# A change to a kernel

A Trainium2 kernel in raw Bass. Each change is traced through the code before it is run; then its result is given, and at the end why.

## The inputs

From the reference program:

~~~python
D_MODEL = 1024
BATCH = 1
SEQ = 1024
DEPTH = 1
GRID_W = 64
CTX_LEN = 256
EPS = 1e-6
CONV_CH = 256
CONV_WIDTH = 31
GDN_HEADS = 4
GDN_DK = 64
GDN_DV = 64
GDN_WIDTH = GDN_HEADS * GDN_DV
GDN_QKV = 2 * GDN_HEADS * GDN_DK + GDN_WIDTH
SHORT_CONV = 5
GDN_CHUNK = 64
HEAD_DIM = 64
ATTN_Q_HEADS = 8
ATTN_KV_HEADS = 2
ATTN_GROUP = ATTN_Q_HEADS // ATTN_KV_HEADS
ATTN_WIDTH = ATTN_Q_HEADS * HEAD_DIM
Q_BLOCK = 128
ROPE_THETA = 10000.0
MIX_WIDTH = CONV_CH + GDN_WIDTH + ATTN_WIDTH
N_GROUPS = 4
EXPERTS_PER_GROUP = 8
N_EXPERTS = N_GROUPS * EXPERTS_PER_GROUP
TOP_K = 2
D_EXPERT = 512
MOE_BLOCK = 128
IN_SIZES = (GDN_QKV, 2 * GDN_HEADS, 2 * GDN_HEADS,
            ATTN_KV_HEADS * HEAD_DIM, ATTN_KV_HEADS * HEAD_DIM,
            CONV_CH, CONV_CH, GDN_WIDTH, ATTN_WIDTH)
CTX_STATE_COLS = GDN_QKV + 4 * GDN_HEADS + 2 * ATTN_KV_HEADS * HEAD_DIM
D_IN = CTX_STATE_COLS + 2 * CONV_CH + GDN_WIDTH + ATTN_WIDTH
kernel_name = "hybrid_conv_deltanet_gqa_hmoe_dit"
~~~

The reference program's inputs, by name, type and shape:

~~~text
x: float32 [1, 1024, 1024]
c: float32 [1, 1024]
ctx: float32 [1, 256, 1024]
c_ctx: float32 [1024]
mod_w: float32 [1, 1024, 6144]
mod_b: float32 [1, 6144]
norm1_g: float32 [1, 1024]
norm2_g: float32 [1, 1024]
w_in: float32 [1, 1024, 2320]
conv_dw_w: float32 [1, 31, 256]
conv_dw_b: float32 [1, 256]
conv_ln_g: float32 [1, 256]
conv_ln_b: float32 [1, 256]
conv_pw_w: float32 [1, 256, 256]
conv_pw_b: float32 [1, 256]
gdn_conv_w: float32 [1, 5, 768]
gdn_a_log: float32 [1, 2, 4]
gdn_dt_bias: float32 [1, 2, 4]
gdn_norm_g: float32 [1, 64]
attn_q_norm_g: float32 [1, 64]
attn_k_norm_g: float32 [1, 64]
w_out: float32 [1, 1024, 1024]
router_group_w: float32 [1, 1024, 4]
router_group_b: float32 [1, 4]
router_expert_w: float32 [1, 1024, 32]
router_expert_b: float32 [1, 32]
expert_w_gate: float32 [1, 32, 1024, 512]
expert_w_up: float32 [1, 32, 1024, 512]
expert_w_down: float32 [1, 32, 512, 1024]
final_norm_g: float32 [1024]
~~~

## The kernel

This version passes the check below. Parts that the changes do not touch are left out, as marked.

~~~python
from contextlib import ExitStack
import concourse.bass as bass
from concourse import mybir
F32 = mybir.dt.float32
F32R = mybir.dt.float32r
I32 = mybir.dt.int32
U32 = mybir.dt.uint32
ALU = mybir.AluOpType
ACT = mybir.ActivationFunctionType
AX = mybir.AxisListType
P = 128
D = 1024
KT = D // P
L, LC = 1024, 256
NT, NCT = L // P, LC // P
TA = NT + NCT
TOK = L + LC
# ... lines 18 to 21 left out
NE, NG, EPG, FE = 32, 4, 8, 512
# ... lines 23 to 25 left out
def constants():
# ... lines 27 to 34 left out
    cst = np.concatenate([np.asarray(m, np.float32) for m in wide_masks + narrow], axis=1)
    row = np.repeat(np.arange(L // 64), 64).astype(np.float32)
    col = (np.arange(L) % 64).astype(np.float32)
    inv = (10000.0 ** (-np.arange(16, dtype=np.float32) / 16)).astype(np.float32)
    ang = np.stack([row[:, None] * inv, col[:, None] * inv], axis=1)
    cos = np.cos(ang).astype(np.float32)
    sin = np.sin(ang).astype(np.float32)
    ctab = np.stack([cos, cos], axis=2).reshape(L, 64)
    stab = np.stack([-sin, sin], axis=2).reshape(L, 64)
    rope = np.concatenate([ctab, stab], axis=1).astype(np.float32)
# ... lines 45 to 47 left out
def trunk(nc, x, c, ctx_in, c_ctx, mod_w, mod_b, norm1_g, norm2_g, w_in,
# ... lines 49 to 51 left out
          expert_w_gate, expert_w_up, expert_w_down, final_norm_g, cst, rope, out):
    ctx = ExitStack()
    with ctx:
        live = []
        def sem(name):
            live.append(nc.alloc_semaphore(name))
            return live[-1]
# ... lines 59 to 66 left out
        psum = ctx.enter_context(nc.psum_tensor("psum", [P, 8, 512], F32))
        def at(kb, *dims, dt=F32):
            n = 1
            for d in dims:
                n *= d
            o = int(kb * 256)
            v = arena[:, o:o + n] if o < CUT else small[:, o - CUT:o - CUT + n]
            if dt != F32:
                v = v.bitcast(dt)
            if len(dims) == 2:
                v = v.rearrange("p (a b) -> p a b", a=dims[0])
            elif len(dims) == 3:
                v = v.rearrange("p (a b c) -> p a b c", a=dims[0], b=dims[1])
            elif len(dims) == 4:
                v = v.rearrange("p (a b c d) -> p a b c d", a=dims[0], b=dims[1], c=dims[2])
            return v
# ... lines 83 to 94 left out
        def drow(v, n=P):
            return v.flatten().partition_broadcast(n)
# ... lines 97 to 103 left out
        cvg = at(186.25, 2, L + CW - 1)
# ... lines 105 to 115 left out
        epst = at(o + .5, 1)
        ropet, cacc, kn = at(149, NT, P), at(131, 2, L), at(51, TA, KVH, HD)
        ktmp, qtmp = at(56, TA, KVH, HD), [at(59, QH, HD), at(61, QH, HD)]
        sqc, lstd = at(141, 2, 2, 512), [at(141, 512), at(145, 512)]
        mean_w, ones = at(63, P), at(63.5, HD)
        ssh, rsh, eps_h = at(88.5, 96), at(89, 96), at(89.5, 2)
        wtap_r = at(186.25 + 15 / 256, 1024)
        sacc = at(201, 1284)
        dwT, gwT = at(206.125, 2, CW), at(206.375, 6, SW)
        ccol = at(206.5, 4, 2)
# ... lines 126 to 132 stand in the diff
        s_w12, s_w12b, s_wkv, s_w3, s_modb = sem("s_w12"), sem("s_w12b"), sem("s_wkv"), sem("s_w3"), sem("s_modb")
        s_ring = [sem(f"s_ring{i}") for i in range(3)]
        s_pads, s_cs = sem("s_pads"), sem("s_cs")
        s_slice, s_modrow, s_cols, s_colv = sem("s_slice"), sem("s_modrow"), sem("s_cols"), sem("s_colv")
        s_gates = sem("s_gates")
        s_ssq, s_std, s_rstd, s_xn = sem("s_ssq"), sem("s_std"), sem("s_rstd"), sem("s_xn")
        s_pj, s_pja, s_pjd = sem("s_pj"), sem("s_pja"), sem("s_pjd")
        s_tap, s_tapt, s_tapv, s_col, s_gain, s_rope = (sem("s_" + n) for n in ("tap", "tapt", "tapv", "col", "gain", "rope"))
        s_pad2, s_sc, s_silu, s_conv = (sem("s_" + n) for n in ("pad2", "sc", "silu", "conv"))
        s_kv, s_ssk, s_stdk, s_kn = (sem("s_" + n) for n in ("kv", "ssk", "stdk", "kn"))
        s_sqp, s_ssq2, s_std2, s_rec, s_vq, s_pq = (sem("s_" + n) for n in ("sqp", "ssq2", "std2", "rec", "vq", "pq"))
        s_ones, s_mean, s_xc, s_sqc, s_var, s_lstd, s_lrec, s_ln, s_hc = (
            sem("s_" + n) for n in ("ones", "mean", "xc", "sqc", "var", "lstd", "lrec", "ln", "hc"))
        qn = qtok.rearrange("p t (h d) -> p t h d", d=HD)
        idr = at_r("ident_r", 88, P)
        attnT, convT = at(17, 4, L), at(33, 2, L)
        zero_one = at(154.625, 2)
        kTh = at_r("kTh", 64, KVH, TOK)
        kTl = at_r("kTl", 74, KVH, TOK)
        pT = at(90, 8, 512)
        acc = at(106, 2, 2, 512)
        inv = at(14, 512)
        q_hl = [at_r(f"q_hl{i}", kb, 4, P) for i, kb in enumerate((84, 86, 57, 55))]
# ... lines 156 to 167 stand in the diff
        s2_pwm, s2_out, s2_ev = sem("s2_pwm"), sem("s2_out"), sem("s2_ev")
        SPLIT_DVE = 2
        JOBS, PAIRS = 2 * QH, QH
        KTL = TA
        KCH = [(0, 512), (512, 512), (1024, 256)]
        MISC = 3
        GROUPS = [(0, 2), (2, 4), (6, 4)]
# ... lines 175 to 200 left out
        def evac_jobs(eng, me, n0, n1):
            for n in range(n0, n1):
# ... lines 203 to 210 left out
                if kind == "xT":
                    a0, na = GROUPS[i]
                    w = 1 if i == 0 else 0
                    dst, src = hT[:, j, a0 * P:(a0 + na) * P], b[:, 0:na * P]
                    if e == "A":
                        nc.scalar.activation(dst, src, ACT.Identity, bias=colB1[:, j, w:w + 1],
                                             scale=colA1[:, j, w:w + 1]).then_inc(done, 1)
                    else:
                        nc.vector.tensor_scalar(dst, src, colA1[:, j, w:w + 1], colB1[:, j, w:w + 1],
# ... lines 220 to 231 left out
                if kind == "qkv":
                    t0, nt = CHUNKS[j]
                    o = 2 + t0 + (4 if j else 0)
                    dst, src = qkvT[:, i, o:o + nt], b[:, 0:nt]
                elif kind == "kv":
                    nc.scalar.activation(ab[:, i, :], b[:, 0:16], ACT.Copy)
                    dst, src = kvtok[:, i, :], b[:, 16:272]
# ... lines 239 to 241 left out
                elif kind == "q":
# ... lines 243 to 245 left out
                    dst, src = qtok[:, i, :], b
                if e == "A":
                    nc.scalar.activation(dst, src, ACT.Copy).then_inc(done, 1)
                else:
                    nc.vector.tensor_copy(dst, src).then_inc(done, 1)
# ... lines 251 to 270 left out
        def conformer_step():
# ... lines 272 to 277 left out
            if j == 0:
                nc.vector.wait_ge(s_pjd, evacuated(27 + 4 * m, "D"))
                ins = nc.vector.tensor_scalar(cacc[:, m, :], cvg[:, m, 0:L], dwT[:, m, 0:1], ccol[:, 0, m:m + 1],
                                              ALU.mult, ALU.add)
            else:
                ins = nc.vector.scalar_tensor_tensor(cacc[:, m, :], cvg[:, m, j:j + L], dwT[:, m, j:j + 1],
# ... lines 284 to 286 left out
        def split_queries(eng, e, n, hi, split, before_):
            hh, h = divmod(n, QH)
            src, dst = qn[:, hh * 4:hh * 4 + 4, h, :], q_hl[n % 4]
            if n >= 4:
                eng.wait_ge(s2_row, n - 3)
            e.tensor_copy(dst[:, :, 0:64], src).then_inc(hi, 1)
            eng.wait_ge(hi, before_ + 1)
            e.tensor_tensor(dst[:, :, 64:128], src, dst[:, :, 0:64], ALU.subtract).then_inc(split, 1)
# ... lines 295 to 307 left out
        def queries(act, n):
# ... lines 309 to 311 left out
            nc.scalar.activation(qT2[n % 4], psum[:, MISC, :], ACT.Copy).then_inc(s2_qt, 1)
# ... lines 313 to 337 left out
        def row_out(act, n):
# ... lines 339 to 341 left out
            nc.scalar.activation(qTm[n % 4], psum[:, MISC, :], ACT.Copy).then_inc(s2_rowv, 1)
# ... lines 343 to 395 left out
        def _(pool):
            nc.gpsimd.memset(eps_h[:, 0:1], EPS)
            nc.gpsimd.memset(eps_h[:, 1:2], 64 * EPS)
            nc.gpsimd.memset(epst, EPS).then_inc(s_pads, 1)
            pool.wait_ge(s_tapt, 1)
            for v in (cvg[:, :, 0:15], cvg[:, :, 15 + L:30 + L]):
# ... lines 402 to 437 left out
        def _(act):
# ... lines 439 to 441 left out
            for a in range(TA):
# ... lines 443 to 447 left out
                if a in (1, 5, 9):
# ... lines 449 to 451 left out
                    nc.scalar.activation(rstd[:, a0:a0 + na], ssq[:, a0:a0 + na], ACT.Sqrt, bias=epst,
# ... lines 453 to 467 left out
            nc.scalar.activation(idr, ident, ACT.Copy).then_inc(s2_idr, 1)
            act.wait_ge(s_ssk, 1)
            nc.scalar.activation(ssh[:, 64:84], ssh[:, 64:84], ACT.Sqrt, bias=eps_h[:, 0:1], scale=1.0 / HD).then_inc(s_stdk, 1)
            def keys_out(g0):
                for g in range(g0, g0 + 3):
# ... lines 473 to 475 left out
                    nc.scalar.activation(kTh[:, v, o:o + w], psum[:, g % 3, 0:w], ACT.Copy).then_inc(s2_ktv, 1)
            for t in range(NT):
# ... lines 478 to 480 left out
                nc.scalar.activation(v, v, ACT.Sqrt, bias=eps_h[:, 1:2], scale=1.0).then_inc(s_std2, 1)
                if t == 0:
                    for hh in range(2):
                        act.wait_ge(s_var, hh + 1)
                        nc.scalar.activation(lstd[hh], psum[:, 2 * hh, :], ACT.Sqrt, bias=eps_h[:, 0:1]).then_inc(s_lstd, 1)
# ... lines 486 to 488 left out
            for m in range(2):
                nc.scalar.activation(cacc[:, m], cacc[:, m], ACT.Silu,
                                     bias=ccol[:, 2, m:m + 1], scale=ccol[:, 1, m:m + 1]).then_inc(s_hc, 1)
# ... lines 492 to 774 left out
        front.close()
        middle = ExitStack()
        b2 = middle.enter_context(nc.Block())
        def heads_of(p):
            return 2 * p, 2 * p + 1
        def order2(p, j, b):
            return 2 * KTL * p + 4 * (j // 2) + 2 * b + j % 2
# ... lines 782 to 795 stand in the diff
                        k = 2 * (KTL - 3) * p + 2 * (j - 3) + b
                        pool.wait_ge(s2_exp, order2(p, j, b) + 1)
                        if j == 3:
                            pool.wait_ge(s2_first, 2 * p + b + 1)
                        else:
                            pool.wait_ge(s2_add, k - 1)
                        nc.gpsimd.tensor_tensor(acc[:, p % 2, b], acc[:, p % 2, b], pT[:, order2(p, j, b) % 8], ALU.add
# ... lines 803 to 848 left out
        def _(act):
# ... lines 850 to 860 left out
            def raw_out(p):
                hh, m = divmod(p, QH // 2)
                act.wait_ge(s2_pv, KTL * (p + 1))
                nc.scalar.activation(attnT[:, m, hh * 512:(hh + 1) * 512], psum[:, 7, :], ACT.Copy).then_inc(s2_ev, 1)
            for p in range(PAIRS):
                more = p + 1 < PAIRS
                for jj in range(KTL // 2):
# ... lines 868 to 880 left out
                    if p < 4 and jj == 4:
                        m, hh = p % 2, p // 2
                        act.wait_ge(s2_pwm, p + 1)
                        nc.scalar.activation(convT[:, m, hh * 512:(hh + 1) * 512], psum[:, MISC, :], ACT.Identity,
                                             bias=ccol[:, 3, m:m + 1]).then_inc(s2_out, 1)
# ... lines 886 to 889 left out
        def _(pe):
# ... lines 891 to 932 left out
            pe.wait_ge(s2_pw, 16)
# ... lines 934 to 1013 left out
        gdnT = at(57, 2, L)
        low_h = nc.dram_tensor("low_blocks", (TA, P, 512), F32)
        inv_h = nc.dram_tensor("inverse_blocks", (2, 8, TA, 8 * 256), F32)
# ... lines 1017 to 1022 left out
        early_dram = nc.dram_tensor("early_out", (L, 512), F32).ap()
        third = ExitStack()
        b3 = third.enter_context(nc.Block())
        def sems(names):
            return (sem("s3_" + n) for n in names.split())
# ... lines 1028 to 1033 left out
        s3_dlow, s3_dinc, s3_G, s3_Q, s3_L, s3_PT = sems("dlow dinc G Q L PT")
        s3_low = [sem("s3_low0"), sem("s3_low1")]
        s3_sys, s3_base, s3_back, s3_inv = ([sem(f"s3_{n}{g}") for g in range(2)] for n in ("sys", "base", "back", "inv"))
# ... lines 1037 to 1039 left out
        s3_est = [sem("s3_est0"), sem("s3_est1")]
# ... lines 1041 to 1065 left out
        def inverse_in(eng, g, n):
            s0, ns = SLOTS[g]
            v = (XT_all, X_all)[n]
            for m in range(8):
                rows = bass.AP(inv_h, ((n * 8 + m) * TA + 2 * s0) * 8 * 256, [[16, 16], [256, 16 * ns], [1, 16]])
# ... lines 1071 to 1074 left out
        def _(sp):
# ... lines 1076 to 1081 left out
            def collect(t):
                g = group(t)
                sp.wait_ge(s3_low[t % 2], 16 * (t // 2 + 1))
                for n in range(8):
                    q0 = t % 2 * 64 + n * 8
                    diagonal = bass.AP(low_h, t * P * 512 + n * 16 * 512 + n % 4 * 16, [[64, 8], [512, 16], [1, 16]])
# ... lines 1088 to 1194 left out
        def _(act):
            link = [0]
            def chain(ins):
                link[0] += 1
                bump(act, s3_a, ins, link[0])
            def tokens(t):
                act.wait_ge(s3_tr, 2 * t + 1)
                nc.scalar.activation(tok[:, t, 0:2].rearrange("p a h d -> p (a h d)"), psum[:, 2 * t % 4, :], ACT.Copy
# ... lines 1203 to 1213 left out
            nc.scalar.activation(gy, gy, ACT.Ln, bias=1.0).then_inc(s3_abs, 1)
# ... lines 1215 to 1218 left out
            nc.scalar.activation(v[:, :, 0], v[:, :, 0], ACT.Sqrt, bias=e2[:, 1:2], scale=float(HD))
            nc.scalar.activation(v[:, :, 1], v[:, :, 1], ACT.Sqrt, bias=e2[:, 0:1], scale=1.0).then_inc(s3_stdn, 1)
            def transposed(t):
# ... lines 1222 to 1227 left out
                nc.scalar.activation(kqT[:, t % 2, 0:na], psum[:, 0, 0:na * P].rearrange("p (a n) -> p a n", a=na), ACT.Copy)
                nc.scalar.activation(kbT[:, t % 2], psum[:, 1, :].rearrange("p (a n) -> p a n", a=4), ACT.Copy
# ... lines 1230 to 1246 left out
            for t in range(1, TA):
                transposed(t)
                decayed(t)
                if t <= 5:
                    zeros = ident[:, 0:HD].unsqueeze(1).unsqueeze(1).broadcast_to([P, 2, 8, HD])
                    nc.scalar.activation(XT_all[:, 2 * t - 2:2 * t], zeros, ACT.Copy, scale=0.0).then_inc(s3_clear, 1)
# ... lines 1253 to 1257 left out
            def early_sums(t):
# ... lines 1259 to 1261 left out
                nc.scalar.activation(early_y[t % 2], psum[:, EARLY_BANK[t], :], ACT.Copy).then_inc(s3_ey, 1)
# ... lines 1263 to 1276 left out
            def merged(t, level):
                act.wait_ge(s3_WT, 2 * t + 1 + level)
                for c_ in range(2):
                    last = nc.scalar.activation(WT_[half(c_), t % 2], bank(4 * (t % 2) + c_)[half(c_)], ACT.Copy)
                last.then_inc(s3_WTv, 1)
            def corner(t):
                act.wait_ge(s3_R32, t + 1)
                for c_ in range(2):
                    r = slice(64 * c_ + 32, 64 * c_ + 64)
                    last = nc.scalar.activation(X_all[r, t, 4:8, 0:32], bank(4 * (t % 2) + 2 + c_)[r, 4:8, 0:32], ACT.Copy)
                last.then_inc(s3_T1, 1)
            def outputs(t):
# ... lines 1289 to 1292 left out
                for c_ in range(2):
                    last = nc.scalar.activation(wT_all[:, t, :, half(c_)], bank(b0 + c_)[:, 0:4], ACT.Copy)
                last.then_inc(s3_wv, 1)
                if lat(t):
                    act.wait_ge(s3_u, t + 1)
                    for i in range(2):
                        last = nc.scalar.activation(qgT_all[:, t - NCT, 2 * i:2 * i + 2],
                                                    psum[:, b0 + i, 256:512].rearrange("p (h n) -> p h n", h=2), ACT.Copy)
# ... lines 1301 to 1309 left out
        def _(dve):
            link = [0]
            def chain(ins):
                link[0] += 1
                bump(dve, s3_v, ins, link[0])
# ... lines 1315 to 1381 left out
            def base(g, steps):
# ... lines 1383 to 1401 left out
            for t in range(TA):
# ... lines 1403 to 1413 left out
                if t == LAST_TILE[0]:
                    base(0, range(1, 16))
# ... lines 1416 to 1440 left out
            for t in range(TA):
# ... lines 1442 to 1445 left out
                if t < 5:
                    base(1, range(1 + 3 * t, 4 + 3 * t))
        @b3.tensor
        def _(pe):
# ... lines 1450 to 1544 left out
            def blocks(b, t, lhs, rhs, which=range(8)):
                for a in which:
# ... lines 1547 to 1567 left out
            def second(t):
# ... lines 1569 to 1612 left out
            second(0)
            for t in range(TA):
# ... lines 1615 to 1618 left out
                if t + 1 < TA:
                    second(t + 1)
# ... lines 1621 to 1638 left out
        def sems4(names):
            return (sem("s4_" + n) for n in names.split())
# ... lines 1641 to 1683 left out
        def _(act):
            for i in range(4, STEPS):
                for d in range(2):
# ... lines 1687 to 1692 left out
                    nc.scalar.activation(o1s[r, i % 2].rearrange("p h n -> p (h n)"), psum[r, 4 + d, 0:256], ACT.Copy
                                         ).then_inc(s4_o1c, 1)
            act.wait_ge(s4_oss, 1)
            nc.scalar.activation(oss, oss, ACT.Sqrt, bias=epst, scale=1.0 / HD).then_inc(s4_std, 1)
            for n in range(4):
                m, hh = divmod(n, 2)
                act.wait_ge(s4_yt, n + 1)
                nc.scalar.activation(gdnT[:, m, hh * 512:(hh + 1) * 512], psum[:, n, :], ACT.Copy).then_inc(s4_yv, 1)
            for t in range(NT):
# ... lines 1702 to 1707 left out
                nc.scalar.activation(rstd[:, t:t + 1], ssq[:, t:t + 1], ACT.Sqrt, bias=epst, scale=1.0 / D
# ... lines 1709 to 1712 left out
            def chain(ins):
                link[0] += 1
                bump(dve, s4_v, ins, link[0])
# ... lines 1716 to 1849 left out
            for n in range(2 * NT):
                if n >= 4:
                    pe.wait_ge(s4_ev, n - 3)
                    pe.wait_ge(s4_early, 16)
                    sums(n)
                project(n, late_k).then_inc(s4_mm, 1)
        fourth.close()
# ... lines 1857 to 1862 stand in the diff
            return (0, P, "rank", r),
        def three_and_one(r):
            return (0, 96, "rank", r), (96, 32, "rank", 20 + r)
        def halves(r):
            return (0, 64, "rank", r), (64, 64, "rank", r + 1)
        quarters = tuple((32 * i, 32, "rank", 22 + i) for i in range(4))
        STEPS6 = [three_and_one(6), full(1), halves(12), three_and_one(7), halves(14), full(2), three_and_one(8), spill(0),
                  quarters, full(0), full(0), halves(16), three_and_one(9), halves(18), full(3), full(4),
                  three_and_one(10), halves(20), three_and_one(11), full(5)]
        NS = len(STEPS6)
        SHARED = {s for s in range(1, NS) if STEPS6[s] == STEPS6[s - 1]}
# ... lines 1874 to 1877 left out
        def first_row(s):
            _, width, kind, r = STEPS6[s][0]
            if kind == "spill":
                return LOOP_ROW + r * P
            if r == 0:
                return P if s in SHARED else 0
            return (r + 1) * P if r < 12 else (13 + (r - 12) // 2) * P if r < 22 else 18 * P
# ... lines 1885 to 1894 left out
        sel1, sel2, selS = at(169, NT, NE), at(170, NT, NE), at(171, NT, NE)
        before = at(172, NE, NT + 1)
# ... lines 1897 to 1900 left out
        rk, cap, base, diff, lim = (at(178 + .125 * i, NE) for i in range(5))
        gt, gt2, onehot = (at(179 + .125 * i, NE) for i in range(3))
        keyc, rkc, exf = at(179.5, 1), at(179.53125, 1), at(179.625, NE + 1)
        ended = at(180, NE, NE)
        blkf = at(184, NE)
        slf1, slf2 = at(184.75, NT), at(184.875, NT)
        e_row, g_row, j_row, b_row = at(186, NE), at(186.25, NE), at(186.5, 8), at(186.75, NE)
        rev_row, rev_col, e_col = at(187, NE), at(187.25, 1), at(187.3125, 1)
        rbias = at(188, NG + NE)
# ... lines 1910 to 1916 stand in the diff
        table, loop_rows, loop_mark = at(193, NB, dt=I32), at(193.5, 1, dt=I32), at(193.75, NE + 3)
        loop_zero = at(193.53125, 1, dt=I32)
        loop_y = at(193.5625, NE + 1, dt=I32)
        row_hot, blk, above = at(32, 2, NT, P), at(41, 2, NT, 2, NB), at(60.75, 2, NT, NB + 1)
# ... lines 1921 to 1928 stand in the diff
            return (sem("s5_" + n) for n in names.split())
        s5_wr, s5_early, s5_iota, s5_rows, s5_ex, s5_loop = sems5("wr early iota rows ex loop")
        s5_v, s5_t, s5_ta, s5_td = sems5("v t ta td")
        s5_lt, s5_lta, s5_ltd, s5_l, s5_le, s5_exp, s5_e2 = sems5("lt lta ltd l le exp e2")
        s5_sel, s5_rank, s5_slot, s5_ord = sems5("sel rank slot ord")
        s5_gt, s5_rk, s5_hot, s5_exf = sems5("gt rk hot exf")
        s5_xn, s5_lane, s5_tab, s5_table = sems5("xn lane tab table")
        FT = FE // P
        RING_KB = (16, 97, 113, 129, 145, 0, 32, 48, 161)
        NR = len(RING_KB)
# ... lines 1939 to 1945 stand in the diff
        done6 = {"G": s6_G, "U": s6_U, "D": s6_D}
        from6 = {"G": gw, "U": uw, "D": dw}
        order6 = []
        for s in range(NS):
            for kind, u in (("G", s), ("U", s), ("D", s - 1)):
                if u >= 0 and u not in SHARED:
                    order6 += [(kind, u, h) for h in range(WIDTH[u])]
# ... lines 1953 to 1955 left out
        LOOP_SLOT = {"G": place6["G", NS - 1, 0], "U": place6["U", NS - 1, 0], "D": place6["D", NS - 2, 0]}
        LOOP_SLOT = {kind: (slot, max(n for s_, n, _ in place6.values() if s_ == slot))
                     for kind, (slot, _, _) in LOOP_SLOT.items()}
        LAST_SLOT = len(order6) % NR, len(order6) // NR + 1, order6[-NR]
        assert LAST_SLOT[0] not in [slot for slot, _ in LOOP_SLOT.values()]
        def expert_in(sp, kind, s, h):
            slot, n, before_ = place6[kind, s, h]
            _, _, group, r = STEPS6[s][h]
            if group == "spill":
                ex = sp.value_load(spill_e[0:1, r:r + 1], min_val=0, max_val=NE - 1)
            else:
                ex = sp.value_load(exs[0:1, r:r + 1], min_val=0, max_val=NE - 1)
            if before_:
                sp.wait_ge(done6[before_[0]], last_use(before_[1]) + 1)
            sp.dma_start(ring6[slot], from6[kind][:, bass.ds(ex, 1)].rearrange("p e f -> p (e f)")).then_inc(s6_w[slot], 16)
        EARLY6 = 5
        @b5.sync
        def _(sp):
# ... lines 1974 to 1978 left out
            for t in range(NT):
                sp.dma_start(xn_dram[t * P:(t + 1) * P, :], xn[t]).then_inc(s5_xn, 16)
# ... lines 1981 to 1985 left out
        def _(pool):
# ... lines 1987 to 1992 left out
            e.memset(loop_zero, 0)
            e.memset(gpad, NEG)
            f = dict(allow_small_or_imprecise_dtypes=True)
            e.iota(e_row, [[1, NE]], base=0, channel_multiplier=0, **f)
            e.iota(g_row, [[1, NG], [0, EPG]], base=0, channel_multiplier=0, **f)
            e.iota(j_row, [[P, 8]], base=0, channel_multiplier=0, **f)
            e.iota(b_row, [[1, NE]], base=0, channel_multiplier=0, **f)
            e.iota(rev_row, [[-1, NE]], base=NE - 1, channel_multiplier=0, **f)
# ... lines 2001 to 2007 stand in the diff
            e.iota(loop_y[:, 0:1], [[0, 1]], base=first_row(NS - 1) // P, channel_multiplier=0, **f).then_inc(s5_iota, 1)
        @b5.scalar
        def _(act):
            for n in range(2 * KT):
                hh, k = divmod(n, KT)
                if k % 2 == 0:
                    act.wait_ge(s5_t, n + 1)
                    nc.scalar.activation(h2T[:, hh, k], psum[:, n % 4, :], ACT.Identity, bias=colB2[:, k:k + 1],
                                         scale=colA2[:, k:k + 1]).then_inc(s5_ta, 1)
            act.wait_ge(s5_lt, 1)
            nc.scalar.activation(lgT[0:NG + NE, 0], psum[0:NG + NE, 4, :], ACT.Copy).then_inc(s5_lta, 1)
            act.wait_ge(s5_le, 1)
            nc.scalar.activation(gexp, gexp, ACT.Exp).then_inc(s5_exp, 1)
# ... lines 2021 to 2027 stand in the diff
            nc.scalar.activation(loop_w[:, 0:1], psum[:, 4, b:b + 1], ACT.Copy).then_inc(s5_table, 1)
        @b5.vector
        def _(dve):
            e = nc.vector
            link = [0]
            def chain(ins):
                link[0] += 1
                bump(dve, s5_v, ins, link[0])
# ... lines 2036 to 2067 left out
            for m, i, f_, sel in ((m1, i1, i1f, sel1), (m2, i2, i2f, sel2)):
# ... lines 2069 to 2075 left out
                chain(e.tensor_tensor(sel, erow, f_.broadcast_to([P, NT, NE]), ALU.is_equal))
                if sel is sel1:
                    chain(e.scalar_tensor_tensor(le, sel, NEG, le, ALU.mult, ALU.add))
            m1v, m2v = m1[:, :, 0], m2[:, :, 0]
            e.tensor_tensor(e2, m2v, m1v, ALU.subtract).then_inc(s5_le, 1)
            chain(e.tensor_tensor(selS, sel1, sel2, ALU.add))
# ... lines 2082 to 2093 left out
            e.scalar_tensor_tensor(key, psum[:, 7, 256:256 + NE], float(NE), rev_row, ALU.mult, ALU.add)
            chain(e.scalar_tensor_tensor(keyc[0:NE], psum[0:NE, 7, 288:289], float(NE), rev_col[0:NE], ALU.mult, ALU.add))
# ... lines 2096 to 2103 left out
            e.tensor_scalar(base, rank, 12.0, float(P), ALU.min, ALU.mult)
            for v, (lo, hi) in zip(steps, ((0, 1), (12, 22), (22, 26), (26, NE))):
                e.tensor_scalar(v, rank, float(lo), float(hi), ALU.max, ALU.min)
            chain(e.tensor_scalar(steps[4], rank, 26.0, -1440.0, ALU.is_ge, ALU.mult))
            for v, size, below in zip(steps, (128.0, 64.0, 32.0, 128.0), (6, 12, 22, None)):
                if below:
                    e.scalar_tensor_tensor(cap, rank, float(below), cap, ALU.is_lt, ALU.add)
                else:
                    e.tensor_scalar(cap, cap, 32.0, 32.0, ALU.mult, ALU.add)
                chain(e.scalar_tensor_tensor(base, v, size, base, ALU.mult, ALU.add))
            chain(e.scalar_tensor_tensor(base, steps[4], -float(12 * 64 + 22 * 32 + 26 * P), base, ALU.add, ALU.add))
# ... lines 2115 to 2121 left out
            chain(e.tensor_tensor_scan(bend, nbs, zer, 0.0, ALU.add, ALU.add))
            chain(e.tensor_tensor(bst, bend, nbs, ALU.subtract))
            chain(e.scalar_tensor_tensor(diff, bst, float(P), cap, ALU.mult, ALU.subtract))
            chain(e.scalar_tensor_tensor(diff, diff, float(LOOP_ROW), base, ALU.add, ALU.subtract))
            def wide(row):
                return row.unsqueeze(1).broadcast_to([P, NT, NE])
            ranks = psum[:, 7, 0:NT * NE].rearrange("p (t n) -> p t n", t=NT)
            chain(e.tensor_tensor(late, ranks, wide(cap), ALU.is_ge))
# ... lines 2130 to 2139 stand in the diff
                chain(e.tensor_tensor(above[:, n], at_slot.broadcast_to([P, NT, NB + 1]),
                                      blk_edge.unsqueeze(1).broadcast_to([P, NT, NB + 1]), ALU.is_ge))
                e.tensor_tensor(blk_w[:, n], above[:, n, :, 0:NB], above[:, n, :, 1:NB + 1], ALU.subtract)
# ... lines 2143 to 2149 stand in the diff
            dve.wait_ge(s5_lane, 2)
            chain(e.tensor_tensor(ended[0:1], bend[0:1].unsqueeze(1).broadcast_to([1, NE, NE]),
                                  b_row[0:1].unsqueeze(2).broadcast_to([1, NE, NE]), ALU.is_le))
            chain(e.tensor_reduce(blkf[0:1], ended[0:1], AX.X, ALU.add))
            chain(e.tensor_scalar(blkf[0:1], blkf[0:1], float(NE - 1), None, ALU.min))
            e.tensor_copy(spill_e[0:1], blkf[0:1, 0:SPILL])
            e.tensor_copy(loop_e[0:1, 1:1 + NE - SPILL], blkf[0:1, SPILL:])
# ... lines 2157 to 2162 stand in the diff
                hh, k = divmod(n, KT)
                if n >= 4:
                    if n % 2 == 0:
                        pe.wait_ge(s5_ta, n // 2 - 1)
                    else:
                        pe.wait_ge(s5_td, n // 2 - 1)
                for t in range(4):
# ... lines 2170 to 2200 left out
            for n in range(2):
                pe.wait_ge(s5_lane, n + 1)
                for t in range(NT):
                    last = nc.tensor.matmul(psum[:, 4, 0:2 * NB], row_hot[:, n, t], blk[:, n, t].rearrange("p a b -> p (a b)"),
# ... lines 2205 to 2207 left out
        xg = at(177, D)
        xT = at(181, KT, P)
        hid, hT = at(185, FE), at(189, FT, P)
        ye = at(194.5, D)
        gate2 = at(187, 512), at(191, 512)
        sixth = ExitStack()
        b6 = sixth.enter_context(nc.Block())
# ... lines 2215 to 2226 stand in the diff
        def trips(eng):
            return eng.value_load(loop_n[0:1, 0:1], min_val=1, max_val=NE)
        def row_block(rows, b):
            if isinstance(b, int):
                return rows[b * P:(b + 1) * P, :]
            return rows.rearrange("(b p) n -> b p n", p=P)[bass.ds(b, 1)].rearrange("b p n -> (b p) n")
        def rows_of(s):
            return first_row(s) // P if isinstance(s, int) and s < NS else s + (LOOP_ROW // P + SPILL - NS)
        @b6.sync
        def _(sp):
            sp.wait_ge(s5_loop, 1)
            for s in range(NS):
# ... lines 2239 to 2244 left out
            def loop_in(kind, i, at_):
                slot = LOOP_SLOT[kind][0]
                ex = sp.value_load(loop_e[0:1, bass.ds(at_, 1)], min_val=0, max_val=NE - 1)
                sp.wait_ge(done6[kind], i + (NS if kind != "D" else NS - 1))
                sp.dma_start(ring6[slot], from6[kind][:, bass.ds(ex, 1)].rearrange("p e f -> p (e f)")
                             ).then_inc(s6_w[slot], 16)
            with sp.Fori(0, n) as i:
                loop_in("G", i, i + 1)
                loop_in("U", i, i + 1)
                loop_in("D", i, i)
            ex = sp.value_load(loop_e[0:1, bass.ds(n, 1)], min_val=0, max_val=NE - 1)
# ... lines 2256 to 2263 stand in the diff
            sp.wait_ge(s7_st, 16 * NT)
        @b6.gpsimd
        def _(pool):
            def rows_in(s):
                b = rows_of(s)
                if isinstance(b, int):
                    which = table[:, b:b + 1]
                else:
                    which = loop_rows
                    col = table[:, bass.ds(b, 1)]
# ... lines 2274 to 2301 stand in the diff
            def tokens(s):
                act.wait_ge(s6_X, s + 1)
                for k in range(4):
                    last = nc.scalar.activation(xT[:, k], psum[:, 2, k * P:(k + 1) * P], ACT.Identity,
                                                bias=colB2[:, k:k + 1], scale=colA2[:, k:k + 1])
                last.then_inc(s6_xA, 1)
            def gate(s):
                act.wait_ge(s6_G, s + 1)
                nc.scalar.activation(hid, psum[:, 0, :], ACT.Silu).then_inc(s6_sg, 1)
# ... lines 2311 to 2328 stand in the diff
            tokens(0)
            for s in range(NS):
                step(s)
# ... lines 2332 to 2338 stand in the diff
                    act.wait_ge(s7_ssq, t)
                nc.scalar.activation(sq7, x1[:, t], ACT.Square, accum_out=ssq[:, t:t + 1]).then_inc(s7_ssq, 1)
                act.wait_ge(s7_ssq, t + 1)
                nc.scalar.activation(rstd[:, t:t + 1], ssq[:, t:t + 1], ACT.Sqrt, bias=epst, scale=1.0 / D).then_inc(s7_std, 1)
        @b6.vector
        def _(dve):
            dve.wait_ge(s5_table, 2)
# ... lines 2346 to 2356 left out
            def result(s, stored):
                dve.wait_ge(s6_D, s + 1)
                if stored is not None:
                    dve.wait_ge(s6_yst, stored)
                if isinstance(s, int):
                    w = wtab[:, first_row(s) // P:first_row(s) // P + 1]
                else:
                    w = loop_w[:, bass.ds(s - (NS - 1), 1)]
                for hh in range(2):
                    last = nc.vector.scalar_tensor_tensor(ye[:, 512 * hh:512 * hh + 512], psum[:, 4 + hh, :], w, gate2[hh],
                                                          ALU.mult, ALU.mult)
                last.then_inc(s6_yD, 1)
            def step(s):
                hidden(s)
                tokens(s + 1)
                if not isinstance(s, int) or s:
                    result(s - 1, None if isinstance(s, int) and s == 1 else (s - 1) * 16)
            tokens(0)
            for s in range(NS):
                step(s)
            n = trips(dve)
            with dve.Fori(0, n) as i:
                step(i + NS)
            result(n + (NS - 1), (n + (NS - 1)) * 16)
            def rows_added(t):
                if t in POOL_SUMS:
# ... lines 2383 to 2391 stand in the diff
                    rows_added(t)
                if t:
                    u = t - 1
                    if u == 0:
                        dve.wait_ge(s7_row, 16)
                    dve.wait_ge(s7_std, u + 1)
                    nc.vector.reciprocal(rstd[:, u:u + 1], rstd[:, u:u + 1]).then_inc(s7_rstd, 1)
                    dve.wait_ge(s7_rstd, u + 1)
                    nc.vector.scalar_tensor_tensor(yo[:, u], x1[:, u], rstd[:, u:u + 1], gainF, ALU.mult, ALU.mult
                                                   ).then_inc(s7_out, 1)
        @b6.tensor
        def _(pe):
            def tokens(s):
                pe.wait_ge(s6_xg, (s + 1) * 16)
                for k in range(KT):
                    last = nc.tensor.transpose(psum[:, 2 + k // 4, (k % 4) * P:(k % 4 + 1) * P], xg[:, k::KT], ident)
# ... lines 2408 to 2417 left out
            def landed(kind, s):
                ws = []
                if isinstance(s, int) and s < NS:
                    for h, (first, width, _, _) in enumerate(STEPS6[s]):
                        slot, n, _ = place6[kind, owner(s), h]
                        pe.wait_ge(s6_w[slot], 16 * n)
                        ws.append((first, width, ring6[slot]))
                else:
                    slot, n = LOOP_SLOT[kind]
                    pe.wait_ge(s6_w[slot], (s + (n + 1 - (NS if kind != "D" else NS - 1))) * 16)
                    ws.append((0, P, ring6[slot]))
                return ws
            def gate(s):
                pe.wait_ge(s6_xA, s + 1)
                pe.wait_ge(s6_xD, s + 1)
                if not isinstance(s, int) or s:
                    pe.wait_ge(s6_sg, s)
                product(0, xT, landed("G", s), KT, slice(0, FE)).then_inc(s6_G, 1)
            def up(s):
                if not isinstance(s, int) or s:
                    pe.wait_ge(s6_h, s)
                product(1, xT, landed("U", s), KT, slice(0, FE)).then_inc(s6_U, 1)
            def down(s, ws=None):
                pe.wait_ge(s6_hT, s + 1)
                if not isinstance(s, int) or s:
                    pe.wait_ge(s6_yD, s)
# ... lines 2444 to 2446 left out
                last.then_inc(s6_D, 1)
            def hidden(s):
                pe.wait_ge(s6_h, s + 1)
                if not isinstance(s, int) or s:
# ... lines 2451 to 2462 left out
            for s in range(NS):
                step(s, s - 1 if s else None)
            n = trips(pe)
            with pe.Fori(0, n) as i:
                step(i + NS, i + (NS - 1))
            slot, count, _ = LAST_SLOT
            pe.wait_ge(s6_w[slot], 16 * count)
            down(n + (NS - 1), [(0, P, ring6[slot])])
        sixth.close()
_INS = ["x", "c", "ctx", "c_ctx", "mod_w", "mod_b", "norm1_g", "norm2_g", "w_in",
# ... lines 2473 to 2475 left out
        "expert_w_gate", "expert_w_up", "expert_w_down", "final_norm_g"]
def kernel(**inputs):
# ... lines 2478 to 2484 left out
    for name, a in named:
        arrays[f"in_{name}"] = a
        args.append(nc.dram_tensor(f"in_{name}", a.shape, mybir.dt.from_np(a.dtype), kind="ExternalInput").ap())
    out = nc.dram_tensor("out", (1, L, D), F32, kind="ExternalOutput").ap()
# ... lines 2489 to 2491 left out
~~~

## The check

Each version is built for the chip and then run in the instruction-level simulator with its race detector on. The run must end, and the outputs must be finite and agree with the reference within bounds. A version can fail by a data race, a semaphore race, a deadlock, NaN or inf, wrong values, a read of memory that it has not written, or a refusal by the build. The simulator fills memory that was never written with NaN and refuses most reads of bytes that still belong to an earlier tile.

## Change 1, to the kernel above

~~~diff
--- before.py
+++ after.py
@@ -126,7 +126,7 @@
         qgr, kgr = at(206.53125, HD), at(206.78125, HD)
         NX = 19 + NE + 5
         xn_dram = nc.dram_tensor("normed_rows", (L, D), F32).ap()
-        y_dram = nc.dram_tensor("expert_out", (NX * P, D), F32).ap()
+        y_dram = nc.dram_tensor("expert_out", (2 * L, D), F32).ap()
         gate_dram = nc.dram_tensor("gate_rows", (2, D), F32).ap()
         s_small, s_id = sem("s_small"), sem("s_id")
         s_x = [sem(f"s_x{i}") for i in range(TA)]
@@ -156,12 +156,11 @@
         qT2 = [at_r(f"qT2_{i}", kb, 512) for i, kb in enumerate((51, 139, 0, 4))]
         qTm = [at_r(f"qTm_{i}", kb, 512) for i, kb in enumerate((53, 202.5, 2, 6))]
         wpw = at(61, 2, 256)
-        zrow = at(201, 256)
         s2_kt, s2_ktv, s2_ktl, s2_zo, s2_zk, s2_zero, s2_idr = (
             sem("s2_" + n) for n in ("kt", "ktv", "ktl", "zo", "zk", "zero", "idr"))
         s2_t, s2_qt, s2_a, s2_nm, s2_row, s2_rowv = (sem("s2_" + n) for n in ("t", "qt", "a", "nm", "row", "rowv"))
         s2_hi, s2_qs, s2_hi2, s2_qs2 = sem("s2_hi"), sem("s2_qs"), sem("s2_hi2"), sem("s2_qs2")
-        s2_zrow, s2_fill, s2_pw = sem("s2_zrow"), sem("s2_fill"), sem("s2_pw")
+        s2_pw = sem("s2_pw")
         s2_st, s2_exp, s2_pv, s2_first, s2_add, s2_den, s2_rec, s2_o = (
             sem("s2_" + n) for n in ("st", "exp", "pv", "first", "add", "den", "rec", "o"))
         s2_part = sem("s2_part")
@@ -782,14 +781,9 @@
         @b2.sync
         def _(sp):
             sp.dma_start(wpw, conv_pw_w.rearrange("a (k p) n -> p (a k) n", p=P)).then_inc(s2_pw, 16)
-            sp.wait_ge(s2_zrow, 1)
-            sp.dma_start(y_dram.rearrange("(p b) (a n) -> p (b a) n", p=P, n=256),
-                         zrow.unsqueeze(1).broadcast_to([P, NX * D // 256, 256])).then_inc(s2_fill, 16)
             sp.wait_ge(s2_pw, 16)
-            sp.wait_ge(s2_fill, 16)
         @b2.gpsimd
         def _(pool):
-            nc.gpsimd.memset(zrow, 0.0).then_inc(s2_zrow, 1)
             for p in range(PAIRS):
                 for j in range(3, KTL):
                     for b in range(2):
@@ -1857,6 +1851,7 @@
         retire_semaphores()
         CAPS = [256] + [128] * 5 + [96] * 6 + [64] * 10 + [32] * 10
         SPILL = 1
+        NO_ROW = 4 * L
         def spill(j):
             return (0, P, "spill", j),
         def full(r):
@@ -1910,7 +1905,7 @@
         early, ones5 = at(190, P), at(190.5, P)
         i1f, i2f, e2, wsum = at(191.5, NT, 1), at(191.625, NT, 1), at(191.75, NT), at(191.875, NT)
         w1, w2 = at(202.5, NT), at(202.625, NT)
-        slot1, slot2 = at(202.75, NT, dt=I32), at(202.875, NT, dt=I32)
+        out_rows = at(202.75, NX, dt=I32)
         exs, loop_e, loop_n = at(203, NE, dt=I32), at(203.25, NE + 1, dt=I32), at(203.5, 1, dt=I32)
         spill_e = at(203.53125, SPILL, dt=I32)
         NB = NX
@@ -1921,8 +1916,10 @@
         blk_id, blk_w = blk[:, :, :, 0], blk[:, :, :, 1]
         NL = NB - LOOP_ROW // P - SPILL
         wtab, loop_w = at(198.5, NB), at(198.75, NL + 1)
-        blk_edge, lane_row, tok_col = at(184.25, NB + 1), at(181, P), at(185, NT, 1)
+        blk_edge, lane_row, out_col = at(184.25, NB + 1), at(181, P), at(185.5, 2, NT)
         blk_no, lane = at(185.125, 2, NT), at(185.25, 2, NT)
+        second = at(181, NB)
+        loop_out, out_mark = at(194.1875, 1, dt=I32), at(194.25, NE + 3)
         fifth = ExitStack()
         b5 = fifth.enter_context(nc.Block())
         def sems5(names):
@@ -1939,7 +1936,7 @@
         ring6 = [at(kb, 4096) for kb in RING_KB]
         s6_w = [sem(f"s6_w{i}") for i in range(NR)]
         s6_G, s6_U, s6_D = sem("s6_G"), sem("s6_U"), sem("s6_D")
-        s6_xg, s6_col = sem("s6_xg"), sem("s6_col")
+        s6_xg, s6_col, s6_xz, s6_out, s5_xrows = sem("s6_xg"), sem("s6_col"), sem("s6_xz"), sem("s6_out"), sem("s5_xrows")
         gw = expert_w_gate.rearrange("a e (p k) f -> p (a e) (k f)", p=P)
         uw = expert_w_up.rearrange("a e (p k) f -> p (a e) (k f)", p=P)
         dw = expert_w_down.rearrange("a e (p k) f -> p (a e) (k f)", p=P)
@@ -2001,7 +1998,7 @@
             e.iota(rev_col, [[0, 1]], base=NE - 1, channel_multiplier=-1, **f)
             e.iota(blk_edge, [[P, NB + 1]], base=0, channel_multiplier=0, **f)
             e.iota(lane_row, [[1, P]], base=0, channel_multiplier=0, **f)
-            e.iota(tok_col, [[P, NT]], base=0, channel_multiplier=1, **f)
+            e.iota(out_col, [[L, 2], [P, NT]], base=-NO_ROW, channel_multiplier=1, **f)
             e.iota(e_col, [[0, 1]], base=0, channel_multiplier=1, **f).then_inc(s5_iota, 1)
             e.iota(loop_y, [[1, NE + 1]], base=LOOP_ROW // P + SPILL - 1, channel_multiplier=0, **f).then_inc(s5_iota, 1)
             pool.wait_ge(s5_iota, 2)
@@ -2021,7 +2018,7 @@
             act.wait_ge(s5_le, 2)
             nc.scalar.activation(e2, e2, ACT.Exp).then_inc(s5_e2, 1)
             act.wait_ge(s5_tab, 1)
-            nc.scalar.activation(table, psum[:, 4, 0:NB], ACT.Copy).then_inc(s5_table, 1)
+            nc.scalar.activation(out_rows, psum[:, 4, 0:NB], ACT.Copy, bias=float(NO_ROW)).then_inc(s5_table, 1)
             nc.scalar.activation(wtab, psum[:, 4, NB:2 * NB], ACT.Copy)
             nc.scalar.activation(loop_w[:, 1:], psum[:, 4, 2 * NB - NL:2 * NB], ACT.Copy)
             b = NB + first_row(NS - 1) // P
@@ -2130,10 +2127,9 @@
             chain(e.tensor_tensor(late, late, wide(diff), ALU.mult))
             chain(e.tensor_tensor(pos, ranks, wide(base), ALU.add))
             chain(e.tensor_tensor(pos, pos, late, ALU.add))
-            for sel, sf, slot in ((sel1, slf1, slot1), (sel2, slf2, slot2)):
+            for sel, sf in ((sel1, slf1), (sel2, slf2)):
                 chain(e.tensor_tensor(sel, sel, pos, ALU.mult))
                 chain(e.tensor_reduce(sf, sel, AX.X, ALU.add))
-                e.tensor_copy(slot, sf).then_inc(s5_slot, 1)
             dve.wait_ge(s5_xn, 16 * NT)
             for n, (sf, w) in enumerate(((slf1, w1), (slf2, w2))):
                 at_slot = sf.unsqueeze(2)
@@ -2143,7 +2139,7 @@
                 chain(e.tensor_reduce(blk_no[:, n], above[:, n], AX.X, ALU.add))
                 chain(e.tensor_scalar(blk_no[:, n], blk_no[:, n], -float(P), float(P), ALU.mult, ALU.add))
                 chain(e.tensor_tensor(lane[:, n], sf, blk_no[:, n], ALU.add))
-                e.tensor_tensor(blk_id[:, n], blk_w[:, n], tok_col.broadcast_to([P, NT, NB]), ALU.mult)
+                e.tensor_tensor(blk_id[:, n], blk_w[:, n], out_col[:, n].unsqueeze(2).broadcast_to([P, NT, NB]), ALU.mult)
                 chain(e.tensor_tensor(blk_w[:, n], blk_w[:, n], w.unsqueeze(2).broadcast_to([P, NT, NB]), ALU.mult))
                 e.tensor_tensor(row_hot[:, n], lane[:, n].unsqueeze(2).broadcast_to([P, NT, P]),
                                 lane_row.unsqueeze(1).broadcast_to([P, NT, P]), ALU.is_equal).then_inc(s5_lane, 1)
@@ -2157,6 +2153,9 @@
             r = STEPS6[NS - 1][0][3]
             e.tensor_copy(loop_e[0:1, 0:1], exf[0:1, r:r + 1])
             e.tensor_scalar(loop_n[0:1], bend[0:1, NE - 1:NE], -float(SPILL), 1.0, ALU.add, ALU.max).then_inc(s5_loop, 1)
+            dve.wait_ge(s5_table, 1)
+            chain(e.tensor_scalar(second, out_rows, float(L), -float(L), ALU.is_ge, ALU.mult))
+            e.tensor_tensor(table, out_rows, second, ALU.add).then_inc(s5_xrows, 1)
         @b5.tensor
         def _(pe):
             for n in range(2 * KT):
@@ -2215,12 +2214,13 @@
         def sems6(names):
             return (sem("s6_" + n) for n in names.split())
         s6_X, s6_xA, s6_xD, s6_sg, s6_h, s6_H, s6_hT, s6_yD, s6_yst, s6_g2 = sems6("X xA xD sg h H hT yD yst g2")
-        y1, y2 = at(0, NT, D), at(32, NT, D)
+        y12 = at(0, 2, NT, D)
+        y1, y2 = y12[:, 0], y12[:, 1]
         gainF = at(101, D)
         sq7 = at(113, D)
         yo = at(117, NT, D)
-        POOL_SUMS = (5, 6, 7)
-        rows_mark, stores_mark = at(194, 1), at(194.125, 1)
+        POOL_SUMS = (1, 3, 5, 7)
+        rows_mark = at(194, 1)
         s7_y = [sem(f"s7_y{t}") for t in range(NT)]
         s7_row, s7_sum, s7_pair, s7_x2, s7_ssq, s7_std, s7_rstd, s7_out, s7_st = (
             sem("s7_" + n) for n in "row sum pair x2 ssq std rstd out st".split())
@@ -2256,8 +2256,12 @@
             slot, _, before_ = LAST_SLOT
             sp.wait_ge(done6[before_[0]], last_use(before_[1]) + 1)
             sp.dma_start(ring6[slot], dw[:, bass.ds(ex, 1)].rearrange("p e f -> p (e f)")).then_inc(s6_w[slot], 16)
-            sp.wait_ge(s6_D, n + NS)
-            sp.dma_start(gainF, final_norm_g.partition_broadcast(P)).then_inc(s7_row, 16)
+            pairs = y_dram.rearrange("(m t p) n -> t p m n", m=2, p=P)
+            sp.wait_ge(s6_yst, (n + NS) * 16)
+            for t in range(NT):
+                sp.dma_start(y12[:, :, t], pairs[t]).then_inc(s7_y[t], 16)
+                if t == 1:
+                    sp.dma_start(gainF, final_norm_g.partition_broadcast(P)).then_inc(s7_row, 16)
             for t in range(NT):
                 sp.wait_ge(s7_out, t + 1)
                 sp.dma_start(out[0, t * P:(t + 1) * P, :], yo[:, t]).then_inc(s7_st, 16)
@@ -2274,28 +2278,40 @@
                     nc.gpsimd.tensor_tensor(loop_rows, col, loop_zero, ALU.add).then_inc(s6_col, 1)
                     pool.wait_ge(s6_col, s - NS)
                     nc.gpsimd.tensor_tensor(loop_mark[:, bass.ds(s - NS, 1)], epst, epst, ALU.add)
-                nc.gpsimd.indirect_dma_start(xg, None, xn_dram[:, :], bass.IndirectOffsetOnAxis(ap=which, axis=0)
-                                             ).then_inc(s6_xg, 16)
-            pool.wait_ge(s5_table, 1)
+                nc.gpsimd.indirect_dma_start(xg, None, xn_dram[:, :], bass.IndirectOffsetOnAxis(ap=which, axis=0),
+                                             bounds_check=L - 1, oob_is_err=False).then_inc(s6_xg, 16)
+            def rows_out(s):
+                pool.wait_ge(s6_yD, s + 1)
+                if isinstance(s, int):
+                    which = out_rows[:, first_row(s) // P:first_row(s) // P + 1]
+                else:
+                    which = loop_out
+                    b = pool.value_load(loop_y[0:1, bass.ds(s - (NS - 1), 1)], min_val=0, max_val=NX - 1)
+                    nc.gpsimd.tensor_tensor(loop_out, out_rows[:, bass.ds(b, 1)], loop_zero, ALU.add).then_inc(s6_out, 1)
+                    pool.wait_ge(s6_out, s - (NS - 2))
+                    nc.gpsimd.tensor_tensor(out_mark[:, bass.ds(s - (NS - 1), 1)], epst, epst, ALU.add)
+                nc.gpsimd.indirect_dma_start(y_dram[:, :], bass.IndirectOffsetOnAxis(ap=which, axis=0), ye, None,
+                                             bounds_check=2 * L - 1, oob_is_err=False).then_inc(s6_yst, 16)
+            nc.gpsimd.memset(xg, 0.0).then_inc(s6_xz, 1)
+            pool.wait_ge(s6_xz, 1)
+            pool.wait_ge(s5_xrows, 1)
             pool.wait_ge(s5_xn, 16 * NT)
             rows_in(0)
             for s in range(1, NS + 1):
                 pool.wait_ge(s6_X, s)
                 rows_in(s)
+                if s >= 2:
+                    rows_out(s - 2)
             n = trips(pool)
             with pool.Fori(0, n) as i:
                 pool.wait_ge(s6_X, i + (NS + 1))
                 rows_in(i + (NS + 1))
+                rows_out(i + (NS - 1))
             pool.wait_ge(s6_xg, (n + (NS + 1)) * 16)
             nc.gpsimd.tensor_tensor(rows_mark, epst, epst, ALU.add)
-            pool.wait_ge(s6_yst, (n + NS) * 16)
-            nc.gpsimd.tensor_tensor(stores_mark, epst, epst, ALU.add)
-            for t in range(NT):
-                for dst, slot in ((y1, slot1), (y2, slot2)):
-                    nc.gpsimd.indirect_dma_start(dst[:, t], None, y_dram[:, :],
-                                                 bass.IndirectOffsetOnAxis(ap=slot[:, t:t + 1], axis=0)).then_inc(s7_y[t], 16)
+            rows_out(n + (NS - 1))
             for i, t in enumerate(POOL_SUMS):
-                pool.wait_ge(s7_y[t], 32)
+                pool.wait_ge(s7_y[t], 16)
                 nc.gpsimd.tensor_tensor(y1[:, t], y1[:, t], y2[:, t], ALU.add).then_inc(s7_pair, 1)
         @b6.scalar
         def _(act):
@@ -2311,18 +2327,9 @@
             def hidden(s):
                 act.wait_ge(s6_H, s + 1)
                 nc.scalar.activation(hT, psum[:, 6, :].rearrange("p (k n) -> p k n", k=FT), ACT.Copy).then_inc(s6_hT, 1)
-            def result(s):
-                act.wait_ge(s6_yD, s + 1)
-                if isinstance(s, int):
-                    b = first_row(s) // P
-                else:
-                    b = act.value_load(loop_y[0:1, bass.ds(s - (NS - 1), 1)], min_val=0, max_val=NX - 1)
-                act.dma_start(row_block(y_dram, b), ye).then_inc(s6_yst, 16)
             def step(s):
                 gate(s)
                 tokens(s + 1)
-                if not isinstance(s, int) or s:
-                    result(s - 1)
                 hidden(s)
             for hh in range(2):
                 act.dma_start(gate2[hh], drow(gate_dram[1:2, 512 * hh:512 * hh + 512])).then_inc(s6_g2, 16)
@@ -2332,7 +2339,6 @@
             n = trips(act)
             with act.Fori(0, n) as i:
                 step(i + NS)
-            result(n + (NS - 1))
             for t in range(NT):
                 act.wait_ge(s7_x2, t + 1)
                 if t:
@@ -2383,9 +2389,9 @@
                     dve.wait_ge(s7_pair, POOL_SUMS.index(t) + 1)
                     nc.vector.tensor_tensor(x1[:, t], x1[:, t], y1[:, t], ALU.add).then_inc(s7_x2, 1)
                     return
-                dve.wait_ge(s7_y[t], 32)
+                dve.wait_ge(s7_y[t], 16)
                 nc.vector.tensor_tensor(x1[:, t], x1[:, t], y1[:, t], ALU.add).then_inc(s7_sum, 1)
-                dve.wait_ge(s7_sum, t + 1)
+                dve.wait_ge(s7_sum, len([u for u in range(t + 1) if u not in POOL_SUMS]))
                 nc.vector.tensor_tensor(x1[:, t], x1[:, t], y2[:, t], ALU.add).then_inc(s7_x2, 1)
             for t in range(NT + 1):
                 if t < NT:
~~~

### Trace

1. Hunks in order.
   - `y_dram` shrinks to (2L, D).
   - `zrow`, its memset, the zero-fill DMA, `s2_zrow` and `s2_fill` go.
   - `NO_ROW` = 4096 is added.
   - `slot1`/`slot2` become `out_rows`, 56 int32 at 202.75.
   - `tok_col` becomes `out_col` at 185.5. `second` (181), `loop_out` (194.1875) and `out_mark` (194.25) are new.
   - Semaphores `s6_xz`, `s6_out` and `s5_xrows` are new.
   - The iota, the ACT copy with a bias, the slot copies, `blk_id` and the new derivation of `table` change.
   - `y12` and `POOL_SUMS` change. SP loads y pairs. Pool scatters in `rows_out`. ACT loses `result`. The DVE tail counts change.

2. Space. `NX` = 19+32+5 = 56, so `out_rows` takes 224 B, 202.75 to 202.969, below `exs` at 203. `out_col` holds 16 words, 185.5 to 185.5625, between `lane` (ends 185.3125) and `e_row` (186). `loop_out` is one word at 194.1875, clear of `rows_mark` at 194. `out_mark` holds 35 words and ends at 194.387, before `ye` at 194.5. `second` lies on `lane_row`. Is `lane_row` still needed then? Its last reader is the second `row_hot` op, and `dve.wait_ge(s5_lane, 2)` stands before the write of `second`. Closed. Some allocations are left out (1885 to 1900), so overlap with those cannot be checked.

3. Index arithmetic. `out_col[p, n, t]` = 1024n + 128t + p - 4096. Token 5 as second choice gives -3067. The matmul sums one such term per filled lane, and the copy adds 4096, giving 1029 = L+5. An empty lane sums to 0 and gives 4096. All integers are below 2^24, with fp32 operands from `at`. `second` is -1024 where `out_rows` >= 1024, so `table` gives 5, 5, and 3072 for an empty lane. The gather bound L-1 skips 3072; the scatter bound 2L-1 skips 4096. `out_col[:, n].unsqueeze(2)` is [P, NT, 1] and broadcasts to [P, NT, NB].

4. Is the bias on `ACT.Copy` legal and applied? The Trainium skill's ScalarE page gives ACTIVATE as func(scale*in + bias) with immediates allowed; its tables page says Copy's id gets its own operand handling. The kernel already uses a scale on Copy (`scale=0.0`). It does not use a bias there, so a small doubt remains.

5. Who writes what before Pool reads? ACT writes `out_rows` with `s5_table` = 1. DVE waits for 1, chains `second`, then writes `table` with `s5_xrows` = 1. Pool waits for `s5_xrows`, which also covers `out_rows` through DVE. `wtab` still waits for `s5_table` 2.

6. The xg memset precedes that wait. Could it overwrite block 5's scratch at 177 to 181, such as `exf` at 179.625? The last printed DVE readers, the copy into `loop_e` and the `loop_n` op, come before the chained `second`, whose completion DVE waits for before its block ends. Whether closing a block synchronises engines is not printed, but the ACT DMA into `gate2` at 187 and 191 begins block 6 with no wait, over `rev_row` and `i1f`, and depends on the same boundary. No conflict appears.

7. Gather contents. A skipped lane keeps zero from the memset (`s6_xz` awaited) or an older token row: finite. Its weight is 0 and its scatter is skipped. Nothing unwritten enters the transpose.

8. Store counts. Static trips s=2..20 call `rows_out(0)` to `rows_out(18)`, with NS=20. Loop i calls `rows_out(19+i)`, and the tail calls `rows_out(n+19)`. The total is n+20, matching SP's `(n + NS) * 16`. In the loop, `loop_y[0]` is `first_row(19)//P`; index i>=1 gives 19+i if LOOP_ROW/P is 19, agreeing with `rows_of(19+i)`. The last index n <= 32 fits 33 entries. The `s6_out` wait is s-18: 1 at s=19, n+1 at the tail. Matches.

9. Does Pool block the pipeline? Iteration s issues gather s, then waits `s6_yD` >= s-1. DVE's `result(s-2)` sits in `step(s-1)`, behind `tokens(s)`, which needs gather s, already issued. It needs stores 0..s-3, issued at iteration s-1. Middle trip s=10: gather 10, wait yD 9, scatter 8; `result(8)` needs yst 128, stores 0..7, the last issued at trip 9. Loop i=0: gather 21, wait yD 20 from `result(19)` in step 20, whose token work needs gather 21. The tail `result(n+19)` waits for all earlier stores. No cycle follows.

10. Reuse. `ye` is overwritten by `result(s)` after yst >= 16s, so all scatters have landed, none sharing the semaphore in flight. `loop_out` is rewritten after yD >= s+1, which implies scatter s-1 completed and its offsets were read. `xg` is rewritten after `s6_X` >= s.

11. ACT lost `wait_ge(s6_yD, s+1)`, which stood before `hidden(s)` writes `hT`. What keeps `down(s-1)` from still reading `hT`? ACT now waits only for `s6_H`. If PE issues `down(s-1)` before the transposes of `hidden(s)`, the Trainium skill's TensorE rule that MATMULs complete in program order covers it. The order inside PE's `step` is left out (2451 to 2462). The old ACT order, result before hidden, suits down first. This is the weakest closure.

12. DRAM coverage. Each token has two choices, hence rows tok and L+tok once each, and every slot's block is processed; all 2048 rows are written without the zero fill. Removing the fill also removes both its waits, and no printed reader of `zrow` remains. Waits on `s5_slot` are unseen; none is printed, and the old slots were read in block 6.

13. Tail. `pairs[t]` is [p, m, n] with row m*1024+128t+p, matching `y12[:, :, t]`. One DMA per tile gives 16, and both waiters ask for 16. `y12` covers ring slots at 0 to 64. SP waits for all yst, hence all yD and the final D, so the ring readers are finished. `gainF` at 101 follows the same wait; `s7_row` is still 16. `s7_sum`: t=0 gives 1, t=2 gives 2, t=6 gives 4. `s7_pair` for 1, 3, 5, 7 gives 1 to 4. `s7_x2` rises once per tile. Pool sums follow the final scatter issue and wait `s7_y[t]`.

14. Weighing. No printed line yields a fault. The riskiest new access is Pool's scatter out of `ye` and its reuse, closed by `dve.wait_ge(s6_yst, stored)`. Next is ACT's `hT` write without the yD wait, which rests on PE issue order. The remaining doubts are that order, the Copy bias and any unseen `s5_slot` wait. The forecast is a pass.

Verdict before the run: it passes the check (chance of passing: 77 in 100).

### Result

The version passed the check.

## Why change 1 passed

A near version deadlocked:

~~~text
DeadlockException: Deadlock detected!
simulate(): machine quiescent with 17 timeline(s) still parked — deadlock:
  core 0 I-11375: parked on SemWait { wait: SyncWait { sync_type: semaphore, id: 171, ant_name: Some("s7_out"), wait_mode: sem_ge_imm, wait_value: Some(2), wait_reg: None }, receive_overhead_ns: 0 }
  core 0 I-11909: parked on SemWait { wait: SyncWait { sync_type: semaphore, id: 167, ant_name: Some("s7_x2"), wait_mode: sem_ge_imm, wait_value: Some(3), wait_reg: None }, receive_overhead_ns: 4 }
[cut]
~~~

From that version to this one:

~~~diff
--- before.py
+++ after.py
@@ -2392,5 +2392,5 @@
                 dve.wait_ge(s7_y[t], 16)
                 nc.vector.tensor_tensor(x1[:, t], x1[:, t], y1[:, t], ALU.add).then_inc(s7_sum, 1)
-                dve.wait_ge(s7_sum, t + 1)
+                dve.wait_ge(s7_sum, len([u for u in range(t + 1) if u not in POOL_SUMS]))
                 nc.vector.tensor_tensor(x1[:, t], x1[:, t], y2[:, t], ALU.add).then_inc(s7_x2, 1)
             for t in range(NT + 1):
~~~

`POOL_SUMS` becomes `(1, 3, 5, 7)`, so DVE adds the pair itself only for tiles 0, 2, 4 and 6. Only those tiles raise `s7_sum`, each once, to 1, 2, 3 and 4. The wait counts the same set: `len([u for u in range(t + 1) if u not in POOL_SUMS])` gives 1, 2, 3 and 4.

The near version kept `dve.wait_ge(s7_sum, t + 1)`. At t=2 it asks for 3 when only 2 increments exist. DVE stops before the second addition of tile 2, so `s7_x2` stays at 2. That fits the printed wait on `s7_x2` for 3, which ACT makes at t=2. DVE writes `yo` for tile 1 only after `rows_added(2)`, so `s7_out` stays at 1, which fits the wait for 2. The DVE wait itself is not in the printed part of the message; it is very likely among the cut ones.

With the old `(5, 6, 7)`, DVE summed tiles 0 to 4 without a gap, and `t + 1` was then the exact count. The rule comes from the code: a wait may ask for no more increments than its producers can make before it passes, and here the waiting engine is itself the only producer.

The trace in hindsight. The forecast was right. Step 13 decided it: "t=0 gives 1, t=2 gives 2, t=6 gives 4" recounts correctly, as do the `s7_pair` values and the single `s7_y` increment of 16.

One step is false in a value. Step 11 says ACT lost "`wait_ge(s6_yD, s+1)`, which stood before `hidden(s)`"; the removed call was `result(s - 1)`, so the wait there was for s.

Step 11 also rests on left-out PE lines, step 6 on unprinted block-boundary behaviour, and step 2 on allocations left out. The pass settles for the checker the Copy bias of step 4, the order in step 11, the boundary in step 6 and the unseen `s5_slot` wait of step 12. On a chip these are not run.

To carry over. When a change alters which loop trips an engine handles, recount every wait that used the trip number as the count of a semaphore which those trips raise once each: it is right only while the handled trips run from 0 without a gap.
